# A change to a kernel

A Trainium2 kernel in Tile. Each change is traced through the code before it is run; then its result is given, and at the end why.

## The inputs

From the reference program:

~~~python
D_MODEL = 1024
BATCH = 1
SEQ = 2048
DEPTH = 1
N_MIXERS = 2
N_MEM = 256
MEM_HEADS = 4
MEM_HD = 64
SB_HEADS = 12
SB_HD = 64
SB_BLOCK = 128
HG_HEADS = 6
HG_DK = 128
HG_DV = 128
HG_CHUNK = 64
D_FF = 4 * D_MODEL
D_MIX = SB_HEADS * SB_HD + MEM_HEADS * MEM_HD
SB_PROJ = 3 * SB_HEADS * SB_HD + MEM_HEADS * MEM_HD
HG_PROJ = 2 * HG_HEADS * HG_DK + 2 * HG_HEADS * HG_DV + MEM_HEADS * MEM_HD
N_LAYERS_A = (DEPTH + N_MIXERS - 1) // N_MIXERS
N_LAYERS_B = (DEPTH + N_MIXERS - 2) // N_MIXERS
DN_ALPHA = (2 * DEPTH) ** 0.25
DN_BETA = (8 * DEPTH) ** -0.25
LN_EPS = 1e-5
RMS_EPS = 1e-6
kernel_name = "hybrid_stickbreak_hgrn2_memxattn_deepnorm"
_drawn_inputs = setup_inputs
def setup_inputs(seed: int = 0) -> dict:
    key = jax.random.key(seed)
    ks = jax.random.split(key, 16)
    d_hg = HG_HEADS * HG_DK
    nrm = jax.random.normal
    return {
        "x": nrm(ks[0], (BATCH, SEQ, D_MODEL), jnp.float32),
        "mem": nrm(ks[1], (BATCH, N_MEM, D_MODEL), jnp.float32),
        "w_in_sb": nrm(ks[2], (N_LAYERS_A, D_MODEL, SB_PROJ), jnp.float32) * D_MODEL ** -0.5,
        "w_in_hg": nrm(ks[3], (N_LAYERS_B, D_MODEL, HG_PROJ), jnp.float32) * D_MODEL ** -0.5,
        "w_mem_kv": nrm(ks[4], (DEPTH, D_MODEL, 2 * MEM_HEADS * MEM_HD), jnp.float32) * D_MODEL ** -0.5,
        "lower_bounds": 1.0 + 0.1 * nrm(ks[5], (DEPTH, d_hg), jnp.float32),
        "hg_norm_g": 1.0 + 0.05 * nrm(ks[6], (N_LAYERS_B, HG_HEADS * HG_DV), jnp.float32),
        "w_out": nrm(ks[7], (DEPTH, D_MIX, D_MODEL), jnp.float32) * (D_MIX ** -0.5 * DN_BETA),
        "ln_mix_g": 1.0 + 0.05 * nrm(ks[8], (DEPTH, D_MODEL), jnp.float32),
        "ln_mix_b": 0.02 * nrm(ks[9], (DEPTH, D_MODEL), jnp.float32),
        "w_up": nrm(ks[10], (DEPTH, D_MODEL, D_FF), jnp.float32) * D_MODEL ** -0.5,
        "w_down": nrm(ks[11], (DEPTH, D_FF, D_MODEL), jnp.float32) * (D_FF ** -0.5 * DN_BETA),
        "ln_ffn_g": 1.0 + 0.05 * nrm(ks[12], (DEPTH, D_MODEL), jnp.float32),
        "ln_ffn_b": 0.02 * nrm(ks[13], (DEPTH, D_MODEL), jnp.float32),
    }
def setup_inputs(seed=0):
    import zlib
    import numpy as np
    out = dict(_drawn_inputs(seed))
    spreads = {}
    factors = {'ln_mix_b': 2.728, 'ln_ffn_b': 2.755}
    for name, (base, spread) in spreads.items():
        noise = np.random.default_rng([zlib.crc32(name.encode()), seed]).standard_normal(out[name].shape)
        drawn = base * np.exp(spread * noise) if base else spread * noise
        out[name] = __import__('jax').numpy.asarray(drawn.astype(out[name].dtype))
    for name, factor in factors.items():
        out[name] = (out[name] * factor).astype(out[name].dtype)
    return out
~~~

## The kernel

This version passes the check below.

~~~python
import math
from contextlib import ExitStack, nullcontext
import concourse.bass as bass
import concourse.tile as tile
from concourse import mybir
from concourse.masks import make_identity
from concourse._compat import with_exitstack
F32 = mybir.dt.float32
F16 = mybir.dt.float16
BF16 = mybir.dt.bfloat16
AF = mybir.ActivationFunctionType
ALU = mybir.AluOpType
AX = mybir.AxisListType
P = 128
C = 512
HD = 64
ALPHA = 2.0 ** 0.25
EPS = 1e-5
SX = 2.0 ** 5
SW = 2.0 ** 11
SP = 2.0 ** 14
SH = 2.0 ** 2
SD = 2.0 ** 12
ISQ = 1.0 / SW
SCORE = HD ** -0.5 / (SX * SX)
ISSUE = mybir.DependencyInfo(mybir.DependencyClass.NoSync, mybir.DependencyReason.DATA)
MASKED = -(2.0 ** 66)
@with_exitstack
def trunk_layer(ctx: ExitStack, tc: tile.TileContext, x, mem, w_in, w_kv, w_out,
                g1, b1, w_up, w_down, g2, b2, out):
    nc = tc.nc
    V, A, G, T = nc.vector, nc.scalar, nc.gpsimd, nc.tensor
    S, D = x.shape
    KT = D // P
    NM = mem.shape[0]
    NMB = NM // P
    MF = w_kv.shape[1] // 2
    SBW = (w_in.shape[1] - MF) // 3
    NP = SBW // P
    MP = MF // P
    NKO = w_out.shape[0] // P
    FF = w_up.shape[1]
    NF = FF // P
    NT = S // P
    NC = S // C
    TB = C // P
    NH = D // C
    HB = KT // 2
    sb = ctx.enter_context(tc.tile_pool(name="sb", bufs=1))
    banks = ExitStack()
    pools = {}
    def open_banks(**bufs):
        banks.close()
        pools["ps"] = banks.enter_context(tc.tile_pool(name="ps", bufs=1, space=bass.MemoryType.PSUM))
        pools["bufs"] = bufs
    ctx.callback(banks.close)
    open_banks(z=4, pt=1, av=1, pj=2)
    dr = ctx.enter_context(tc.tile_pool(name="dr", bufs=1, space=bass.MemoryType.DRAM))
    DMA_DIAG = (2, 3)
    BUFS = dict(X=16, g=15, st=3, ws=5, et=7, p2=6, tt=2, pw=4)
    def sbt(tag, shape, dt, name):
        return sb.tile(shape, dt, tag=tag, name=name, bufs=BUFS[tag])
    def pst(tag, name):
        return pools["ps"].tile([P, C], F32, tag=tag, name=name, bufs=pools["bufs"][tag])
    free_banks = [("pj",)]
    bank_i = [0]
    def pst_any(name):
        bank_i[0] += 1
        return pst(free_banks[0][bank_i[0] % len(free_banks[0])], name)
    idf = sb.tile([P, P], F32, name="idf")
    make_identity(nc, idf)
    idb = sb.tile([P, P], BF16, name="idb")
    make_identity(nc, idb)
    mask = sb.tile([P, P], BF16, name="mask")
    G.memset(mask, MASKED)
    G.affine_select(out=mask, in_=mask, pattern=[[1, P]], compare_op=ALU.is_ge, fill=0.0,
                    base=0, channel_multiplier=-1)
    zero = sb.tile([P, 1], F32, name="zero")
    V.memset(zero, 0.0)
    hot = [0]
    clock = [None]
    due = {}
    def later(n, fn):
        if clock[0] is None:
            fn()
        else:
            due.setdefault(clock[0] + n, []).append(fn)
    def run(work):
        for _ in work:
            pass
    def split_w(w, src, scale, on_pool):
        if on_pool:
            V.tensor_scalar(src, src, scale, None, ALU.mult)
            V.tensor_copy(w[:, 0, :], src)
            G.tensor_tensor(w[:, 1, :], src, w[:, 0, :], ALU.subtract)
        else:
            A.activation(w[:, 0, :], src, AF.Copy, scale=scale)
            V.scalar_tensor_tensor(w[:, 1, :], src, scale, w[:, 0, :], ALU.mult, ALU.subtract)
        return w
    def early():
        return tc.high_priority() if hot[0] else nullcontext()
    W = {}
    def load_w(key, src, shape, n, tag="ws"):
        s = sbt("st", shape, F32, f"s{key}")
        w = sbt(tag, [P, 2, D], F16, f"w{key}")
        W[key] = w
        with early():
            nc.sync.dma_start(s, src)
        flat = s if len(shape) == 2 else s.rearrange("p k f -> p (k f)")
        def high():
            with early():
                A.activation(w[:, 0, :], flat, AF.Copy, scale=SW)
                later(1, low)
        def low():
            with early():
                V.scalar_tensor_tensor(w[:, 1, :], flat, SW, w[:, 0, :], ALU.mult, ALU.subtract)
        later(n, high)
    def load_cols(w, c0, key, n=3):
        load_w(key, w[:, c0:c0 + P].rearrange("(k p) f -> p k f", p=P), [P, KT, P], n)
    def cols(key):
        return W[key].rearrange("p j (k f) -> p j k f", f=P)
    def split_ps(hi, lo, src, scale):
        with early():
            A.activation(hi, src, AF.Copy, scale=scale)
            V.scalar_tensor_tensor(lo, src, scale, hi, ALU.mult, ALU.subtract)
    xT = {}
    def make_xT(store, src_tiles, c, nm):
        for h in range(2):
            for j in range(2):
                t = sbt("X", [P, HB, C], F16, f"{nm}{j}{c}_{h}")
                for k in range(HB):
                    store[c, j, h * HB + k] = t[:, k, :]
            for k in range(h * HB, (h + 1) * HB):
                pt = pst(("pt", "z")[k % 2], f"xt{c}_{k}")
                for i in range(TB):
                    T.transpose(pt[:, i * P:(i + 1) * P], src_tiles[i][:, k * P:(k + 1) * P], idf)
                split_ps(store[c, 0, k], store[c, 1, k], pt, SX)
    def xs(store, c, j, k, sl=slice(0, C)):
        return store[c, j, k][:, sl]
    PASSES = ((0, 0), (0, 1), (1, 0))
    mT = []
    kvm = []
    def mem_load():
        kvm.append(sbt("g", [P, 2, 2 * MP * NM], F16, "kvm"))
        memt = []
        for m in range(NMB):
            t = sbt("st", [P, D], F32, f"mem{m}")
            nc.sync.dma_start(t, mem[m * P:(m + 1) * P, :])
            memt.append(t)
        mT.extend(sbt("ws", [P, KT, NM], F16, f"mT{j}") for j in range(2))
        for k2 in range(KT // 2):
            pt = pst(("pt", "z")[k2 % 2], f"mt{k2}")
            for kk in range(2):
                for m in range(NMB):
                    T.transpose(pt[:, kk * NM + m * P:kk * NM + (m + 1) * P],
                                memt[m][:, (2 * k2 + kk) * P:(2 * k2 + kk + 1) * P], idf)
            ptv = pt.rearrange("p (k m) -> p k m", m=NM)
            split_ps(mT[0][:, 2 * k2:2 * k2 + 2, :], mT[1][:, 2 * k2:2 * k2 + 2, :], ptv, SX)
    def km():
        return kvm[0][:, 0].rearrange("p (h j m) -> p h j m", j=2, m=NM)
    def vm():
        return kvm[0][:, 1].rearrange("p (m h j f) -> p m h j f", m=NMB, h=MP, j=2)
    def mem_keys(hp, wt):
        wt = cols(wt)
        pp = pst_any(f"kmp{hp}")
        n = 0
        for k in range(KT):
            for a, b in PASSES:
                T.matmul(pp[:, :NM], lhsT=wt[:, a, k, :], rhs=mT[b][:, k, :], start=n == 0, stop=n == 3 * KT - 1)
                n += 1
        split_ps(km()[:, hp, 0, :], km()[:, hp, 1, :], pp[:, :NM], ISQ)
    def mem_values(hp, wt):
        wt = cols(wt)
        pp = pst_any(f"vmp{hp}")
        for m in range(NMB):
            n = 0
            for k in range(KT):
                for a, b in PASSES:
                    T.matmul(pp[:, m * P:(m + 1) * P], lhsT=mT[b][:, k, m * P:(m + 1) * P], rhs=wt[:, a, k, :],
                             start=n == 0, stop=n == 3 * KT - 1)
                    n += 1
        ppv = pp[:, :NM].rearrange("p (m f) -> p m f", m=NMB)
        split_ps(vm()[:, :, hp, 0, :], vm()[:, :, hp, 1, :], ppv, ISQ)
    kv_work = [(mem_keys, hp, hp * P, f"wkm{hp}") for hp in range(MP)]
    kv_work += [(mem_values, hp, MF + hp * P, f"wvm{hp}") for hp in range(MP)]
    def load_x(c):
        xtile = []
        for i in range(c * TB, (c + 1) * TB):
            t = sbt("g", [P, D], F32, f"x{i}")
            nc.sync.dma_start(t, x[i * P:(i + 1) * P, :])
            xtile.append(t)
        make_xT(xT, xtile, c, "xT")
    def proj_cols(key, c, pp):
        wt = cols(key)
        n = 0
        for a, b in PASSES:
            for k in range(KT):
                T.matmul(pp, lhsT=wt[:, a, k, :], rhs=xs(xT, c, b, k), start=n == 0, stop=n == 3 * KT - 1)
                n += 1
                yield C
    def evict(hi, lo, pp):
        def high():
            A.activation(hi, pp, AF.Copy, scale=ISQ)
            later(1, lambda: V.scalar_tensor_tensor(lo, pp, ISQ, hi, ALU.mult, ALU.subtract))
        later(1, high)
    def q_chunk(key, c, name):
        pp = pst_any("p" + name)
        if c % 2 == 0:
            two = sbt("g", [P, 2, 2, C], F16, name)
            for d in range(2):
                qq[f"{key}_{c + d}"] = two[:, d]
        q = qq[name]
        yield from proj_cols(key, c, pp)
        evict(q[:, 0, :], q[:, 1, :], pp)
    def score_pair(banks, q, i, keys, stop=True):
        for n, (a, b) in enumerate(PASSES):
            for h in range(2):
                rows = slice(h * HD, (h + 1) * HD)
                T.matmul(banks[h], lhsT=q[rows, a, i * P:(i + 1) * P], rhs=keys(b)[rows], start=n == 0,
                         stop=stop and n == 2)
    kept_mix = {}
    mix = [dr.tile([TB, P, NKO, 2, P], F16, name=f"mix{c}") for c in range(NC)]
    def store_mix(av, c, ko, name, end=None):
        last = c == NC - 1 and end is not None and ko >= NP - 2
        t = sbt("tt" if last else "p2", [P, TB, 2, P], F16, name)
        if last:
            kept_mix[ko] = t
        avv = av.rearrange("p (t n) -> p t n", n=P)
        def store():
            nc.sync.dma_start(mix[c][:, :, ko, :, :].rearrange("t p j n -> p t j n"), t)
        if end is None:
            split_ps(t[:, :, 0, :], t[:, :, 1, :], avv, 1.0 / SP)
            store()
            return
        o = sbt("et", [P, TB, P], F32, "o" + name)
        V.scalar_tensor_tensor(o, avv, 1.0 / SP, end[:, :, None].broadcast_to([P, TB, P]), ALU.mult, ALU.add)
        def high():
            A.activation(t[:, :, 0, :], o, AF.Copy)
            (V if ko in kept_mix else G).tensor_tensor(t[:, :, 1, :], o, t[:, :, 0, :], ALU.subtract)
            if ko not in kept_mix:
                later(1, store)
        later(1, high)
    def turn(dst, w, name):
        n = w.shape[1] // P
        src = w.rearrange("p (n s) -> p n s", s=P)
        t = sbt("p2", [P, 2 * TB, P], F16, name)
        hi, lo = t[:, 0:2 * n:2, :], t[:, 1:2 * n:2, :]
        A.activation(hi, src, AF.Copy)
        G.tensor_tensor(lo, src, hi, ALU.subtract)
        nc.sync.dma_start(dst[:, :2 * n, :], t[:, :2 * n, :].rearrange("p n s -> p (n s)"), transpose=True)
    def turn_short(dsts, ws, name):
        n = ws[0].shape[1] // P
        pt = pst("pt", "p" + name)
        for h in range(2):
            for i in range(n):
                T.transpose(pt[:, (h * n + i) * P:(h * n + i + 1) * P], ws[h][:, i * P:(i + 1) * P], idf)
        def split():
            for h in range(2):
                ptv = pt[:, h * n * P:(h + 1) * n * P].rearrange("p (n s) -> p n s", s=P)
                split_ps(dsts[h][:, 0:2 * n:2, :], dsts[h][:, 1:2 * n:2, :], ptv, 1.0)
        later(1, split)
    def av_step(av, vv, pT, i0, first, last):
        for n, (a, b) in enumerate(PASSES):
            for h in range(2):
                T.matmul(av[h * HD:(h + 1) * HD, i0 * P:].rearrange("p (t n) -> p t n", n=P), lhsT=vv(h, a),
                         rhs=pT(h, b)[:, i0:, :], start=first and n == 0, stop=last and n == 2)
    def mem_attend():
        for hp in range(MP):
            load_cols(w_in, 3 * SBW + hp * P, f"qm{hp}")
            for c in range(NC):
                run(q_chunk(f"qm{hp}", c, f"qm{hp}_{c}"))
                q = qq[f"qm{hp}_{c}"]
                pT = sbt("pw", [P, TB, 2 * TB, P], F16, f"pm{hp}_{c}")
                zs = [pst("z", f"zm{hp}_{c}_{n}") for n in range(4)]
                for i in range(TB):
                    score_pair([zs[i // 2 * 2 + h][:, i % 2 * NM:(i % 2 + 1) * NM] for h in range(2)], q, i,
                               lambda j: km()[:, hp, j, :])
                for n in range(4):
                    i0, h = n // 2 * 2, n % 2
                    zv = zs[n].rearrange("p (h m) -> p h m", h=2)
                    mx = sb.tile([P, 2], F32, name="mx", bufs=4)
                    V.tensor_reduce(mx, zv, axis=AX.X, op=ALU.max)
                    nmx = sb.tile([P, 2], F32, name="nmx", bufs=4)
                    V.tensor_scalar(nmx, mx, -SCORE, None, ALU.mult)
                    e = sbt("et", [P, C], F32, f"em{hp}_{c}_{n}")
                    sm = sb.tile([P, 2], F32, name="sm", bufs=4)
                    for i in range(2):
                        A.activation(e[:, i * NM:(i + 1) * NM], zv[:, i, :], AF.Exp, bias=nmx[:, i:i + 1],
                                     scale=SCORE, accum_out=sm[:, i:i + 1])
                    rs = sb.tile([P, 2], F32, name="rs", bufs=4)
                    V.reciprocal(rs, sm)
                    V.tensor_scalar(rs, rs, SP, None, ALU.mult)
                    t = sbt("p2", [P, 2, 2 * NMB, P], F16, f"w{hp}_{c}_{n}")
                    for i in range(2):
                        ei = e[:, i * NM:(i + 1) * NM].rearrange("p (n s) -> p n s", s=P)
                        hi, lo = (t[:, i, j::2, :] for j in range(2))
                        A.activation(hi, ei, AF.Identity, scale=rs[:, i:i + 1])
                        V.scalar_tensor_tensor(lo, ei, rs[:, i:i + 1], hi, ALU.mult, ALU.subtract)
                    for i in range(2):
                        nc.sync.dma_start(pT[:, i0 + i, 2 * NMB * h:2 * NMB * (h + 1), :],
                                          t[:, i].rearrange("p n s -> p (n s)"), transpose=True)
                av = pst("av", f"avm{hp}_{c}")
                for m in range(NMB):
                    av_step(av, lambda h, j: vm()[:, m, hp, j, h * HD:(h + 1) * HD],
                            lambda h, j: pT[:, :, 2 * (h * NMB + m) + j, :], 0, m == 0, m == NMB - 1)
                store_mix(av, c, NP + hp, f"mm{hp}_{c}")
                yield
    kk, qq, vv, vend = {}, {}, {}, {}
    def proj_v(p, c):
        if c == 0:
            vend[p] = sb.tile([P, NC * TB], F32, name="vend", bufs=3)
        if c % 2 == 0:
            vv[p, c // 2] = sbt("g", [P, 2, 2, TB, P], F16, f"v{p}_{c}")
        ends, to = vend[p], vv[p, c // 2][:, c % 2]
        pp = pst_any(f"vp{p}_{c}")
        yield from proj_cols(f"v{p}", c, pp)
        d = sbt("et", [P, C], F32, f"vd{p}_{c}")
        df = sbt("et", [P, C], F32, f"ve{p}_{c}")
        def copy():
            A.activation(d, pp, AF.Copy, scale=ISQ)
            A.activation(ends[:, c * TB:(c + 1) * TB], d[:, P - 1::P], AF.Copy)
            if c:
                A.activation(df[:, 0:1], d[:, 0:1], AF.Identity, bias=ends[:, c * TB - 1:c * TB], scale=-1.0)
            else:
                A.activation(df[:, 0:1], d[:, 0:1], AF.Copy, scale=-1.0)
            later(1, diff)
        def diff():
            V.tensor_tensor(df[:, 1:], d[:, :C - 1], d[:, 1:], ALU.subtract)
            later(1, split)
        def split():
            t = sbt("tt", [P, 2, C], F16, f"vt{p}_{c}")
            A.activation(t[:, 0, :], df, AF.Copy)
            G.tensor_tensor(t[:, 1, :], df, t[:, 0, :], ALU.subtract)
            later(1, lambda: nc.sync.dma_start(to.rearrange("p j t n -> p (j t) n"),
                                               t.rearrange("p j c -> p (j c)"), transpose=True))
        later(1, copy)
    def proj_k(p, c):
        if c == 0:
            kk[p] = [sbt("g", [P, S], F16, f"k{p}_{j}") for j in range(2)]
        pp = pst_any(f"kp{p}_{c}")
        yield from proj_cols(f"k{p}", c, pp)
        hi, lo = (kk[p][j][:, c * C:(c + 1) * C] for j in range(2))
        evict(hi, lo, pp)
    def proj_q(p, c):
        yield from q_chunk(f"q{p}", c, f"q{p}_{c}")
    class Score:
        def __init__(self, p, c, pc, h, i):
            self.p, self.c, self.pc, self.h, self.i = p, c, pc, h, i
            self.diag = pc == c
            self.W = (i + 1) * P if self.diag else C
            self.name = f"{p}_{c}_{pc}_{i}_{h}"
    def score(pair):
        t = pair[0]
        for u in pair:
            u.z = pst("z", "z" + u.name)
        score_pair([u.z[:, :t.W] for u in pair], qq[f"q{t.p}_{t.c}"], t.i,
                   lambda j: kk[t.p][j][:, t.pc * C:t.pc * C + t.W], not t.diag)
        if t.diag:
            for u in pair:
                T.matmul(u.z[:, t.W - P:t.W], lhsT=idb, rhs=mask, start=False, stop=True)
    def stay(pair):
        for t in pair:
            A.activation(t.z[:, :t.W], t.z[:, :t.W], AF.Sigmoid, scale=-SCORE)
    carries = {}
    def scan(pair):
        for t in pair:
            t.e = sbt("et", [P, C], F32, "e" + t.name)
            init = SP if t.diag else carries[t.p, t.c, t.pc + 1][:, t.i, t.h:t.h + 1]
            V.tensor_tensor_scan(t.e[:, t.W - 1::-1], t.z[:, t.W - 1::-1], zero[:, 0:1].broadcast_to([P, t.W]), init,
                                 ALU.mult, ALU.add)
    weights = {}
    def spread(pair):
        t = pair[0]
        key = t.p, t.c, t.pc
        if t.i == 0:
            carries[key] = sb.tile([P, TB, 2], F32, name="carry", bufs=3)
            for h in range(2):
                weights[key, h] = sbt("pw", [P, TB, 2 * TB, P], F16, f"w{t.p}_{t.c}_{t.pc}_{h}")
        if t.diag and t.i not in DMA_DIAG:
            turn_short([weights[key, h][:, t.i] for h in range(2)], [u.e[:, :t.W] for u in pair], "t" + t.name)
        for u in pair:
            if not t.diag or t.i in DMA_DIAG:
                turn(weights[key, u.h][:, t.i], u.e[:, :t.W], "t" + u.name)
            if t.pc > 0:
                A.activation(carries[key][:, t.i, u.h:u.h + 1], u.e[:, 0:1], AF.Copy)
    sums = {}
    def gather(p, c, pc, sblk):
        if pc == c and sblk == 0:
            sums[p, c] = pst("av", f"av{p}_{c}")
        vt = vv[p, pc // 2]
        av_step(sums[p, c], lambda h, j: vt[:, pc % 2, j, sblk, h * HD:(h + 1) * HD],
                lambda h, j: weights[(p, c, pc), h][:, :, 2 * sblk + j, :],
                sblk if pc == c else 0, pc == c and sblk == 0, pc == 0 and sblk == TB - 1)
        if pc == 0 and sblk == TB - 1:
            later(1, lambda: store_mix(sums[p, c], c, p, f"m{p}_{c}", vend[p][:, c * TB:(c + 1) * TB]))
    SHARE = (0.62, 0.89, 0.78, 0.96), 1.0
    OWN = (3100, 4300, 2200, 2500), 1800
    VALUES = 4200, 6500
    BEHIND = 4
    def attention(segments, tail):
        first = nc.cur_bb.bb.instructions[-1] if nc.cur_bb.bb.instructions else None
        steps, starts = [], {}
        for blocks, done, units in segments:
            mine = [[Score(p, c, pc, h, i) for h in range(2)] for p, c in blocks for pc in range(c, -1, -1)
                    for i in range(TB)]
            starts[len(steps)] = units, len(mine), done
            steps += mine
        N = len(steps)
        share = [SHARE[0][t.i] if t.diag else SHARE[1] for t, _ in steps]
        own = [OWN[0][t.i] if t.diag else OWN[1] for t, _ in steps]
        for n, (t, _) in enumerate(steps):
            if t.i == TB - 1 and n + 1 + BEHIND < N:
                own[n + 1 + BEHIND] += VALUES[0] if t.diag else VALUES[1]
        def deal(begin, count, total):
            mine = range(begin, begin + count)
            low, high = 0, 10 * (total + sum(own))
            for _ in range(60):
                rate = (low + high) / 2
                parts = [max(0, rate * share[n] - own[n]) for n in mine]
                low, high = (rate, high) if sum(parts) < total else (low, rate)
            return [sum(parts[:k + 1]) for k in range(count)]
        work, spent, total = None, 0, 0
        for n in range(-1, N + BEHIND + 3):
            clock[0] = n
            if n in starts:
                if work is not None:
                    run(work)
                units, count, done = starts[n]
                begin, spent, total = n, 0, sum(k for k, _ in units)
                plan = deal(n, count, total / done)
                work = (cost for _, u in units for cost in u())
            for fn in due.pop(n, []):
                fn()
            if n + 1 < N:
                score(steps[n + 1])
                stay(steps[n + 1])
            if 0 <= n < N:
                scan(steps[n])
            if 0 <= n - 1 < N:
                spread(steps[n - 1])
                t = steps[n - 1][0]
                if t.i == TB - 1:
                    for sblk in range(TB):
                        later(BEHIND, lambda t=t, sblk=sblk: gather(t.p, t.c, t.pc, sblk))
            if work is not None:
                while spent < min(total, plan[min(n - begin, len(plan) - 1)]):
                    cost = next(work, None)
                    if cost is None:
                        spent = total
                        break
                    spent += cost
                if n >= N:
                    run(work)
            if n == N:
                tail()
        n += 1
        while due:
            clock[0] = n
            for fn in due.pop(n, []):
                fn()
            n += 1
        clock[0] = None
        ins = nc.cur_bb.bb.instructions
        last = {}
        on = first is None
        for i in ins:
            if on and i.engine in ENGINES:
                if i.engine in last:
                    tc.add_manual_dep(i, last[i.engine].name, ISSUE, reason="in order")
                last[i.engine] = i
            on = on or i is first
    gb = {}
    def load_gb(g, b, tiles):
        for nm, t, k in (("g", g, 0), ("b", b, 1)):
            for n in range(NH):
                gb[nm, n] = tiles[n][k]
                nc.sync.dma_start(gb[nm, n], t[n * C:(n + 1) * C].rearrange("(o d) -> o d", o=1).broadcast_to([P, C]))
    def ln_stats(mv, r, name):
        st = sb.tile([P, NH, 6], F32, name="lnst", bufs=3)
        for n in range(NH):
            V.bn_stats(st[:, n, :], r[:, n * C:(n + 1) * C])
        V.bn_aggr(mv, st)
    def ln_rstd(mv, n, eps):
        ve = sb.tile([P, TB], F32, name="lnve", bufs=4)[:, :n]
        V.tensor_scalar(ve, mv[:, :, 1], eps, None, ALU.add)
        sd = sb.tile([P, TB], F32, name="lnsd", bufs=4)[:, :n]
        A.activation(sd, ve, AF.Sqrt)
        rs = sb.tile([P, TB], F32, name="lnrs", bufs=4)[:, :n]
        V.reciprocal(rs, sd)
        t = sb.tile([P, TB], F32, name="lnt", bufs=4)[:, :n]
        V.tensor_tensor(t, rs, rs, ALU.mult)
        V.tensor_tensor(t, t, ve, ALU.mult)
        V.tensor_scalar(t, t, -0.5, 1.5, ALU.mult, ALU.add)
        V.tensor_tensor(rs, rs, t, ALU.mult)
        return rs
    def ln_apply(r, mean, rstd, late, then=None):
        nb = sb.tile([P, 1], F32, name="lnnb", bufs=4)
        V.tensor_scalar(nb, mean, rstd, -1.0, ALU.mult, ALU.mult)
        def scale():
            A.activation(r, r, AF.Identity, bias=nb, scale=rstd)
            later(1, gains)
        def gains():
            for n in range(NH):
                sl = r[:, n * C:(n + 1) * C]
                G.tensor_tensor(sl, sl, gb["g", n], ALU.mult)
            later(1, shifts)
        def shifts():
            for n in range(NH):
                sl = r[:, n * C:(n + 1) * C]
                (G if late > n else V).tensor_tensor(sl, sl, gb["b", n], ALU.add)
            if then is not None:
                then()
        later(1, scale)
    acc = {}
    x1 = dr.tile([NT, P, D], F32, name="x1")
    mixed = {}
    moments = {}
    def out_proj_load(tb, tag="st"):
        c, i = divmod(tb, TB)
        mt = sbt(tag, [P, NKO, 2, P], F16, f"mx{tb}")
        if c == NC - 1:
            nc.sync.dma_start(mt[:, :NP - 2], mix[c][i][:, :NP - 2])
            nc.sync.dma_start(mt[:, NP:], mix[c][i][:, NP:])
        else:
            nc.sync.dma_start(mt, mix[c][i])
        mixed[tb] = mt
        acc[tb] = sbt("X" if tb < NT // 2 else "g", [P, D], F32, f"acc{tb}")
        nc.sync.dma_start(acc[tb], x[tb * P:(tb + 1) * P, :])
    def out_proj(tb, n):
        c, i = divmod(tb, TB)
        mt, a = mixed[tb], acc[tb]
        pp = pst_any(f"op{tb}_{n}")
        m = 0
        if c < NC - 1:
            order = [(k, ab) for ab in PASSES for k in range(NKO)]
        else:
            order = [(k, ab) for ks in ((*range(NP, NKO), *range(NP - 1)), (NP - 1,)) for ab in PASSES for k in ks]
        for k, (ka, kb) in order:
            lhs = kept_mix[k][:, i, ka, :] if c == NC - 1 and NP - 2 <= k < NP else mt[:, k, ka, :]
            T.matmul(pp, lhsT=lhs, rhs=W[f"o{k}"][:, kb, n * C:(n + 1) * C], start=m == 0, stop=m == 3 * NKO - 1)
            m += 1
            yield C
        def add():
            sl = a[:, n * C:(n + 1) * C]
            with early():
                V.scalar_tensor_tensor(sl, sl, ALPHA * SX * SW, pp, ALU.mult, ALU.add)
            if n == NH - 1:
                later(1, stats)
        def stats():
            if i == 0:
                moments[c] = sb.tile([P, TB, 2], F32, name="mv", bufs=2)
            ln_stats(moments[c][:, i, :], a, f"s{tb}")
            if i == TB - 1:
                later(1, norm)
        def norm():
            rs = ln_rstd(moments[c], TB, EPS * (SX * SW) ** 2)
            for j in range(TB):
                later(1 + j, lambda j=j: apply(j, rs))
        def apply(j, rs):
            t = c * TB + j
            keep_rows = (lambda: nc.sync.dma_start(x1[t], acc[t])) if t >= NT // 2 else None
            ln_apply(acc[t], moments[c][:, j, 0:1], rs[:, j:j + 1], 0, keep_rows)
        later(1, add)
    GROUP = 2
    LEAD = 0.1
    SINGLE = 2
    NFP = FF // (2 * P)
    A11, A12, A22, S1, S2, S3, S4 = range(7)
    B11, B21, B22, T1, T2, T3, T4 = range(7)
    A21, B12 = S1, T1
    def split_sb(hi, lo, src, scale):
        with early():
            A.activation(hi, src, AF.Copy, scale=scale)
            V.scalar_tensor_tensor(lo, src, scale, hi, ALU.mult, ALU.subtract)
    def left_operands(half, rows, bank, tiles):
        c0, c1 = 2 * half, 2 * half + 1
        turn = [0]
        for n, s in enumerate((A11, S2, S1, A12, S3, A22, S4)):
            nm = f"op{half}_{s}"
            if n % 2:
                tiles[s] = sbt("pw", [P, TB, 2 * HB, P], F16, nm)
            else:
                tiles[s] = [sbt("g", [P, TB, HB, P], F16, f"{nm}_{j}") for j in range(2)]
        def put(s, i, src):
            if isinstance(tiles[s], list):
                turn[0] += 1
                pt = pst(bank[turn[0] % len(bank)], f"ot{half}_{s}_{i}")
                for k in range(HB):
                    T.transpose(pt[:, k * P:(k + 1) * P], src[:, k * P:(k + 1) * P], idf)
                split_ps(tiles[s][0][:, i], tiles[s][1][:, i], pt.rearrange("p (k n) -> p k n", n=P), SX)
                return
            t = sbt("p2", [P, 2, C], F16, f"ot{half}_{s}_{i}")
            split_sb(t[:, 0], t[:, 1], src, SX)
            with early():
                nc.sync.dma_start(tiles[s][:, i], t.rearrange("p j c -> p (j c)"), transpose=True)
        for i in range(TB):
            a0, a1 = rows(c0, i), rows(c1, i)
            tmp = [sbt(tag, [P, C], F32, f"os{half}_{i}_{n}") for n, tag in enumerate(("et",) * 4)]
            put(A11, i, a0[:, :C])
            with early():
                V.tensor_tensor(tmp[0], a1[:, :C], a1[:, C:], ALU.add)
                V.tensor_tensor(tmp[1], tmp[0], a0[:, :C], ALU.subtract)
            put(S2, i, tmp[1])
            put(S1, i, tmp[0])
            put(A12, i, a0[:, C:])
            with early():
                G.tensor_tensor(tmp[2], a0[:, :C], a1[:, :C], ALU.subtract)
            put(S3, i, tmp[2])
            put(A22, i, a1[:, C:])
            with early():
                G.tensor_tensor(tmp[3], a0[:, C:], tmp[1], ALU.subtract)
            put(S4, i, tmp[3])
            yield
    def operand(tiles, s, j, k):
        return tiles[s][j][:, :, k, :] if isinstance(tiles[s], list) else tiles[s][:, :, j * HB + k, :]
    kept = {}
    def keep(key, t, shape):
        kept[key] = dr.tile(shape, F16, name="kept" + "_".join(map(str, key)))
        nc.sync.dma_start(kept[key], t)
    def right_sums(b11, b12, b21, b22, view, name):
        def diff(x, y, n):
            t = view(sbt("p2", [P, C], F32, f"t{n}_{name}"))
            G.tensor_tensor(t, x, y, ALU.subtract)
            return t
        t1 = diff(b12, b11, 1)
        t2 = diff(b22, t1, 2)
        t3 = diff(b22, b12, 3)
        t4 = diff(b21, t2, 4)
        return t1, t2, t3, t4
    def up_right(fp, nm):
        raw = []
        for i in range(2):
            t = sbt("st", [P, HB, 2 * P], F32, f"wu{nm}_{i}")
            nc.sync.dma_start(t, w_up[i * HB * P:(i + 1) * HB * P, fp * 2 * P:(fp + 1) * 2 * P]
                              .rearrange("(k p) f -> p k f", p=P))
            raw.append(t)
        b11, b12 = raw[0][:, :, :P], raw[0][:, :, P:]
        b21, b22 = raw[1][:, :, :P], raw[1][:, :, P:]
        t1, t2, t3, t4 = right_sums(b11, b12, b21, b22, lambda t: t.rearrange("p (k f) -> p k f", f=P), nm)
        def right(key, *srcs):
            n = len(srcs)
            t = sbt("ws" if n == 2 else "p2", [P, n, 2, HB, P], F16, f"rt{nm}")
            for i, s in enumerate(srcs):
                split_sb(t[:, i, 0], t[:, i, 1], s, SW)
            keep(("up", fp, key), t, [P, n, 2, HB, P])
            return [t[:, i] for i in range(n)]
        r11, rt2 = right(0, b11, t2)
        rt1, r21 = right(1, t1, b21)
        rt3, rt4 = right(2, t3, t4)
        r22, = right(3, b22)
        return r11, rt2, rt1, r21, rt3, rt4, r22
    def up(half, fp, ops, hl, wr, g, plain):
        nm = f"{half}_{fp}"
        if half:
            def right(i, n):
                t = sbt("ws" if n == 2 else "p2", [P, n, 2, HB, P], F16, f"rt{nm}")
                nc.sync.dma_start(t, kept["up", fp, i])
                return [t[:, i] for i in range(n)]
            r11, rt2 = right(0, 2)
            rt1, r21 = right(1, 2)
            rt3, rt4 = right(2, 2)
            r22, = right(3, 1)
        else:
            r11, rt2, rt1, r21, rt3, rt4, r22 = up_right(fp, nm)
        def prod(bank, s, r, start):
            bv = bank.rearrange("p (t n) -> p t n", n=P)
            n = 0
            for a, b in PASSES:
                for k in range(HB):
                    T.matmul(bv, lhsT=r[:, a, k, :], rhs=operand(ops, s, b, k), start=start and n == 0,
                             stop=n == 3 * HB - 1, skip_group_check=not start)
                    n += 1
        def activate(t, s, src=None):
            A.activation(t, t if src is None else src, AF.Relu, scale=math.sqrt(SH) / (SX * SW))
            if s is not None:
                A.activation(hl[s][:, g, 0, :], t, AF.Square)
            A.activation(t, t, AF.Square)
            if s is not None:
                V.tensor_tensor(hl[s][:, g, 1, :], t, hl[s][:, g, 0, :], ALU.subtract)
        def put(s, t):
            split_sb(hl[s][:, g, 0, :], hl[s][:, g, 1, :], t, 1.0)
        def sums(h11, h12, h21, h22):
            s1 = sbt("et", [P, C], F32, f"s1_{nm}")
            V.tensor_tensor(s1, h21, h22, ALU.add)
            put(S1, s1)
            s2 = sbt("et", [P, C], F32, f"s2_{nm}")
            V.tensor_tensor(s2, s1, h11, ALU.subtract)
            put(S2, s2)
            V.tensor_tensor(h21, h11, h21, ALU.subtract)
            put(S3, h21)
            V.tensor_tensor(h12, h12, s2, ALU.subtract)
            put(S4, h12)
        ba = pst("bk", f"upa{nm}")
        bb = pst("bk", f"upb{nm}")
        bc = pst("bk", f"upc{nm}")
        prod(ba, A11, r11, True)
        u1 = sbt("et", [P, C], F32, f"u1_{nm}")
        A.activation(u1, ba, AF.Copy)
        prod(bb, S2, rt2, True)
        u2 = sbt("et", [P, C], F32, f"u2_{nm}")
        V.tensor_tensor(u2, bb, u1, ALU.add)
        prod(bc, S1, rt1, True)
        u3 = sbt("et", [P, C], F32, f"u3_{nm}")
        V.tensor_tensor(u3, bc, u1, ALU.add)
        prod(ba, A12, r21, False)
        h11 = sbt("et", [P, C], F32, f"r_{nm}")
        activate(h11, A11, ba)
        prod(bb, S3, rt3, False)
        V.tensor_tensor(u3, bb, u3, ALU.add)
        prod(bc, S4, r22, False)
        V.tensor_tensor(u2, bc, u2, ALU.add)
        prod(bb, A22, rt4, False)
        V.tensor_tensor(u1, bb, u1, ALU.add)
        activate(u3, A22)
        activate(u1, A21 if plain else None)
        activate(u2, A12)
        if not plain:
            sums(h11, u2, u1, u3)
        if half:
            return
        rows = []
        for f in range(2 * fp, 2 * fp + 2):
            t = sbt("st", [P, D], F32, f"wd{nm}_{f}")
            nc.sync.dma_start(t, w_down[f * P:(f + 1) * P, :])
            rows.append(t)
        b11, b12, b21, b22 = (r[:, n * C:(n + 1) * C] for r in rows for n in range(2))
        ts = (b12,) if plain else right_sums(b11, b12, b21, b22, lambda t: t, "d" + nm)
        for s, t in zip((B11, B21, B22, T1, T2, T3, T4), (b11, b21, b22) + ts):
            split_sb(wr[s][:, g, 0, :], wr[s][:, g, 1, :], t, SD)
            keep(("down", fp, s), wr[s][:, g], [P, 2, C])
    def down(half, n, hl, wr, first, plain):
        c0, c1 = 2 * half, 2 * half + 1
        done = []
        def prod(i, bank, s, r, start):
            m = 0
            for g in range(n):
                for a, b in PASSES:
                    mm = T.matmul(bank, lhsT=hl[s][:, g, a, i * P:(i + 1) * P], rhs=wr[r][:, g, b, :],
                                  start=start and m == 0, stop=m == 3 * n - 1, skip_group_check=not start)
                    if plain and start and m == 0 and len(done) > 3:
                        tc.add_manual_dep(mm.ins, done[-4].ins.name, ISSUE, reason="bank by bank")
                    m += 1
            done.append(mm)
        def add(i, c, h, t, u):
            sl = acc[c * TB + i][:, h * C:(h + 1) * C]
            if first:
                V.scalar_tensor_tensor(sl, sl, ALPHA * SH * SD, t, ALU.mult, ALU.add)
            else:
                V.tensor_tensor(sl, sl, t, ALU.add)
            if u is not None:
                G.tensor_tensor(sl, sl, u, ALU.add)
        if plain:
            for i in range(TB):
                for c, ak in ((c0, (A11, A12)), (c1, (A21, A22))):
                    for h, bk in enumerate(((B11, B21), (B12, B22))):
                        bank = pst("bk", f"dn{half}_{i}_{c}_{h}")
                        prod(i, bank, ak[0], bk[0], True)
                        prod(i, bank, ak[1], bk[1], False)
                        add(i, c, h, bank, None)
                    yield
            return
        for i0 in range(0, TB, 2):
            two = (i0, i0 + 1)
            ba, bb, bc, u1, u2, u3 = {}, {}, {}, {}, {}, {}
            for i in two:
                ba[i] = pst("bk", f"dna{half}_{i}")
                prod(i, ba[i], A11, B11, True)
                u1[i] = sbt("tt", [P, C], F32, f"v1_{half}_{i}")
                A.activation(u1[i], ba[i], AF.Copy)
            for i in two:
                prod(i, ba[i], A12, B21, False)
                add(i, c0, 0, ba[i], None)
            for i in two:
                bb[i] = pst("bk", f"dnb{half}_{i}")
                prod(i, bb[i], S2, T2, True)
                u2[i] = sbt("et", [P, C], F32, f"v2_{half}_{i}")
                V.tensor_tensor(u2[i], bb[i], u1[i], ALU.add)
            for i in two:
                bc[i] = pst("bk", f"dnc{half}_{i}")
                prod(i, bc[i], S1, T1, True)
                add(i, c1, 1, bc[i], None)
            for i in two:
                prod(i, bb[i], S3, T3, False)
                u3[i] = sbt("et", [P, C], F32, f"v3_{half}_{i}")
                V.tensor_tensor(u3[i], bb[i], u1[i], ALU.add)
                sl = acc[c1 * TB + i][:, C:]
                G.tensor_tensor(sl, sl, u3[i], ALU.add)
            for i in two:
                prod(i, bc[i], S4, B22, False)
                add(i, c0, 1, bc[i], u2[i])
            for i in two:
                prod(i, bb[i], A22, T4, False)
                add(i, c1, 0, bb[i], u1[i])
            yield
            yield
    def finish(tbs):
        n = len(tbs)
        mv = sb.tile([P, 2, 2], F32, name="mv2", bufs=3)[:, :n]
        for j, tb in enumerate(tbs):
            ln_stats(mv[:, j, :], acc[tb], f"f{tb}")
        rs = ln_rstd(mv, n, EPS * (SH * SD) ** 2)
        for j, tb in enumerate(tbs):
            a = acc[tb]
            if tb < NT // 2 or tb % TB < TB - 1:
                ln_apply(a, mv[:, j, 0:1], rs[:, j:j + 1], 2 if tb < NT // 2 else 1)
                nc.sync.dma_start(out[tb * P:(tb + 1) * P, :], a)
                continue
            for h in range(NH):
                sl = a[:, h * C:(h + 1) * C]
                V.scalar_tensor_tensor(sl, sl, mv[:, j, 0:1], gb["g", h], ALU.subtract, ALU.mult)
                V.scalar_tensor_tensor(sl, sl, rs[:, j:j + 1], gb["b", h], ALU.mult, ALU.add)
                nc.sync.dma_start(out[tb * P:(tb + 1) * P, h * C:(h + 1) * C], sl)
    def fill(units, n):
        while n > 0 and units:
            try:
                next(units[0])
                n -= 1
            except StopIteration:
                units.pop(0)
    UNIT = 3 * KT * C
    ENGINES = {e.engine for e in (V, A, G, T, nc.sync)}
    def unit(fn, *args):
        return UNIT, lambda: fn(*args)
    def once(fn, *args):
        def go():
            fn(*args)
            return iter(())
        return 0, go
    def qkv_load(p, what):
        return once(load_cols, w_in, {"q": 0, "k": SBW, "v": 2 * SBW}[what] + p * P, f"{what}{p}")
    def out_load(k):
        return once(load_w, f"o{k}", w_out[k * P:(k + 1) * P, :], [P, D], 3, "X")
    def out_units(tbs):
        units = []
        for tb in tbs:
            units += [once(out_proj_load, tb), unit(out_proj, tb - 1, 0), unit(out_proj, tb - 1, 1)]
        return units
    mem_load()
    for c in range(NC):
        if c < len(kv_work):
            fn, hp, c0, nm = kv_work[c]
            load_cols(w_kv, c0, nm)
            fn(hp, nm)
        load_x(c)
    for k, what in enumerate("vkq"):
        load_cols(w_in, (2 * SBW, SBW, 0)[k], f"{what}0")
    members = mem_attend()
    free_banks[0] = ("pj", "pj", "pt")
    for c in range(NC):
        for _ in range(2):
            next(members, None)
        for fn in (proj_v, proj_k, proj_q):
            run(fn(0, c))
    free_banks[0] = ("pj",)
    for what in "vkq":
        load_cols(w_in, {"q": 0, "k": SBW, "v": 2 * SBW}[what] + P, f"{what}1")
    segments = []
    for p in range(NP - 2):
        if p < NP - 3:
            units = [unit(proj_v, p + 1, c) for c in range(NC)]
            units += [unit(fn, p + 1, c) for c in range(NC) for fn in (proj_k, proj_q)]
            if p < NP - 4:
                loads = [qkv_load(p + 2, w) for w in "vkq"]
            else:
                loads = [qkv_load(p + 2, "v"), qkv_load(p + 3, "v")]
        else:
            units = [unit(proj_v, q, c) for q in (p + 1, p + 2) for c in range(NC)]
            units += [unit(fn, q, c) for c in range(2) for q in (p + 1, p + 2) for fn in (proj_k, proj_q)]
            loads = []
            units[4:4] = [qkv_load(p + 1, "k"), qkv_load(p + 1, "q")]
            units[8:8] = [qkv_load(p + 2, "k"), qkv_load(p + 2, "q")]
        for k, load in enumerate(loads):
            units.insert(len(units) - len(loads) + k, load)
        segments.append(([(p, c) for c in range(NC)], 0.95, units))
    a, b = NP - 2, NP - 1
    def kq(p, c):
        return [unit(fn, p, c) for fn in (proj_k, proj_q)]
    def gamma():
        gbt = [sbt("ws", [P, D], F32, f"gb1_{n}") for n in range(NH)]
        load_gb(g1, b1, [(t[:, :C], t[:, C:]) for t in gbt])
    outs = {c: [[once(out_proj_load, tb), unit(out_proj, tb, 0), unit(out_proj, tb, 1)]
                for tb in range(c * TB, (c + 1) * TB)] for c in range(NC - 1)}
    flat = []
    for c in range(NC - 1):
        for load, u0, u1 in outs[c]:
            flat.append([load, u0, u1])
    seq = []
    for j, (load, u0, u1) in enumerate(flat):
        ahead = [flat[j + 1][0]] if j + 1 < len(flat) else []
        seq += ahead + [u0, u1]
    def take(n):
        got, out = 0, []
        while seq and (got < n or seq[0][0] == 0):
            got += seq[0][0] > 0
            out.append(seq.pop(0))
        return out
    def among(units, k):
        return [u for j, unit in enumerate(units) for u in (unit, out_load(k + 2 * j), out_load(k + 2 * j + 1))]
    segments.append(([(a, 0), (b, 0)], 0.9, among(kq(a, 2), 0)))
    segments.append(([(a, 1), (b, 1)], 0.95, among(kq(b, 2), 4) + kq(a, 3)[:1] + [flat[0][0]] + kq(a, 3)[1:] + take(2)))
    segments.append(([(a, 2), (b, 2)], 0.95, kq(b, 3) + [once(gamma)] + take(8)))
    final = take(14)
    final[-1:-1] = [once(out_proj_load, (NC - 1) * TB + i, "ws" if i < TB - 1 else "st") for i in range(TB)]
    segments.append(([(a, 3), (b, 3)], 0.95, final))
    lastly = [out_proj((NC - 1) * TB + i, n) for i in range(TB) for n in range(NH)]
    def tail():
        free_banks[0] = ("z",)
        for work in lastly[:4]:
            for _ in range(3 * (NKO - 1)):
                next(work)
    attention(segments, tail)
    ops = {}
    hot[0] = 1
    fill([left_operands(0, lambda c, i: acc[c * TB + i], ("pt", "pj", "pj"), ops)], 99)
    hot[0] = 0
    for work in lastly:
        run(work)
    open_banks(bk=8)
    gbs = sbt("pw", [P, 4, C], F32, "gb2")
    def x1_rows(c, i):
        t = sbt("st", [P, D], F32, f"xr{c}_{i}")
        nc.sync.dma_start(t, x1[c * TB + i])
        return t
    for half in range(NC // 2):
        if half == 0:
            load_gb(g2, b2, [(gbs[:, 0], gbs[:, 1]), (gbs[:, 2], gbs[:, 3])])
        for f0 in range(0, NFP, GROUP):
            fps = range(f0, min(f0 + GROUP, NFP))
            hl = [sbt("X", [P, GROUP, 2, C], F16, f"hl{half}_{f0}_{s}") for s in range(7)]
            wr = [sbt("g", [P, GROUP, 2, C], F16, f"wr{half}_{f0}_{s}") for s in range(7)]
            last = fps[-1] == NFP - 1
            if half:
                for s in (B11, B21, B22, T1) if last else range(7):
                    for g, fp in enumerate(fps):
                        nc.sync.dma_start(wr[s][:, g], kept["down", fp, s])
            for g, fp in enumerate(fps):
                up(half, fp, ops, hl, wr, g, last)
                if half > 0 and fp == 0:
                    for tb in range(2 * half * TB, 2 * (half + 1) * TB):
                        if tb % 2 == 0:
                            finish([tb - 2 * TB, tb - 2 * TB + 1])
                        acc[tb] = sbt("X", [P, D], F32, f"acc{tb}")
                        nc.sync.dma_start(acc[tb], x1[tb])
            work = down(half, len(fps), hl, wr, f0 == 0, last)
            behind = None
            if last and half + 1 < NC // 2:
                ops = {}
                behind = left_operands(half + 1, x1_rows, ("bk",), ops)
            for n, _ in enumerate(work):
                i = n // 2
                if behind:
                    if n % 2:
                        next(behind)
                elif last:
                    with tc.high_priority():
                        if i >= SINGLE:
                            finish([(2 * half + n % 2) * TB + i])
                        elif n % 2:
                            finish([(2 * half + 1) * TB + i, 2 * half * TB + i])
            if behind:
                fill([behind], 99)
_INS = ['x', 'mem', 'w_in_sb', 'w_mem_kv', 'w_out', 'ln_mix_g', 'ln_mix_b', 'w_up', 'w_down', 'ln_ffn_g', 'ln_ffn_b']
_OUTS = [((1, 2048, 1024), 'float32')]
def kernel(**inputs):
    import numpy as _np
    import concourse.bacc as _bacc
    import concourse.tile as _tile
    from concourse import mybir as _mybir
    from concourse.bass_utils import run_bass_kernel_spmd as _run
    nc = _bacc.Bacc("TRN2", target_bir_lowering=False, num_devices=1, dynamic_dma_scratch_size=1024)
    arrays, args = {}, []
    for name in _INS:
        a = _np.ascontiguousarray(inputs[name])
        arrays[f"in_{name}_dram"] = a
        args.append(nc.dram_tensor(f"in_{name}_dram", a.shape, _mybir.dt.from_np(a.dtype), kind="ExternalInput").ap())
    for i, (shape, dtype) in enumerate(_OUTS):
        dt = _mybir.dt.from_np(_np.dtype(dtype))
        args.append(nc.dram_tensor(f"out_{i}_dram", shape, dt, kind="ExternalOutput").ap())
    with _tile.TileContext(nc, schedule_with_timeline_sim=True) as tc:
        trunk_layer(tc, *[a[0] for a in args])
    r = _run(nc, [arrays], core_ids=[0])
    got = tuple(r.results[0][f"out_{i}_dram"] for i in range(len(_OUTS)))
    return got[0]
~~~

## The check

Each version is built for the chip and then run in the instruction-level simulator with its race detector on. The run must end, and the outputs must be finite and agree with the reference within bounds. A version can fail by a data race, a semaphore race, a deadlock, NaN or inf, wrong values, a read of memory that it has not written, or a refusal by the build. The simulator fills memory that was never written with NaN and refuses most reads of bytes that still belong to an earlier tile. Tile gives a tile its slot at its first write; tiles of one tag take their slots in the order in which the code first writes them, while other ready work may be reordered; a deadlock over slots is found when the kernel is built.

## Change 1, to the kernel above

~~~diff
--- before.py
+++ after.py
@@ -115,7 +115,7 @@
             with early():
                 V.scalar_tensor_tensor(w[:, 1, :], flat, SW, w[:, 0, :], ALU.mult, ALU.subtract)
         later(n, high)
-    def load_cols(w, c0, key, n=3):
+    def load_cols(w, c0, key, n=6):
         load_w(key, w[:, c0:c0 + P].rearrange("(k p) f -> p k f", p=P), [P, KT, P], n)
     def cols(key):
         return W[key].rearrange("p j (k f) -> p j k f", f=P)
@@ -829,7 +829,7 @@
     def qkv_load(p, what):
         return once(load_cols, w_in, {"q": 0, "k": SBW, "v": 2 * SBW}[what] + p * P, f"{what}{p}")
     def out_load(k):
-        return once(load_w, f"o{k}", w_out[k * P:(k + 1) * P, :], [P, D], 3, "X")
+        return once(load_w, f"o{k}", w_out[k * P:(k + 1) * P, :], [P, D], 6, "X")
     def out_units(tbs):
         units = []
         for tb in tbs:
~~~

### Trace

1. Diff.
 - Hunk 1: `load_cols` default `n` goes 3 to 6. Staging tag `st` (3 slots) is held longer; the `ws` halves are written later.
 - Hunk 2: `out_load` goes 3 to 6, same `st` staging, destination tag `X`. No shapes or indices change.

2. Mechanism. `nc.sync.dma_start(s, src)` is emitted at clock L, `high` (ScalarE) at L+6, and `low` (VectorE, last reader of `s`) at L+7; formerly L+3 and L+4. Each clock emits due functions, score/stay of n+1, scan of n, spread of n-1, then work. After `attention`, `add_manual_dep(... "in order")` fixes the order on every engine, sync included.

3. Is a weight read before it is written? The tightest case is `v4`, loaded in segment p=2 after 10 units (122880). Total 147456/0.95 = 155217 gives a rate near 7666; the plan is 120021 at relative step 32 and 125887 at 33. Load 33, high 39, low 40. The next segment starts at 40, and `due.pop(n)` precedes its work. This closes.

4. Segment p=3, rate near 9219. `k4,q4` load at step 11, `k5,q5` at 17. `q5` needs the `st` slot of `k4`, freed at 18. `k4` is first read at 21 (low 18), `k5` at 25 (low 24). Closes, with a one-clock sync stall.

5. Segment 4, clocks renumbered from 0. Steps 0-7 are diagonal; `own` is 9600, 4300, 2200, 2500 twice. Total 24576/0.9 = 27307, rate 8613, plan 0, 3366, 7884, 13653, 13653, 17019, 21537, 27307. Unit one (12288) is passed at clock 3: o0, o1 load. Spent equals total at clock 7, so o2, o3 load through `run(work)` at clock 8. Lows are at 10 and 15.

6. Segment 5 starts at clock 8: steps 8-11 diagonal, 12-15 off-diagonal. Six units: 73728/0.95 = 77608. `own[8]` is 7300 and `own[12]` 6000 through `VALUES`; rate is (77608+43100)/13.26 = 9103. The plan at clocks 8 to 13 is 0, 3802, 8702, 14941, 18044, 25347. o4, o5 load at clock 11; o6, o7 at clock 13, since 25347 exceeds 24576.

7. `st` slots. o3 and o4 take those of o0 and o1, freed at 10. o5 (clock 11) waits for o2's low at 15. o6 waits for o3's low at 15. o7, emitted at 13, waits until one of o4, o5, o6 is released: the earliest low is at 18, after `high` at 17. Formerly that low was at 15.

8. Does the o5 wait close a cycle? Behind it on sync before ScalarE clock 14 are spreads of steps 11 and 12: four `p2` tiles of six. The store of (4,0) is emitted at clock 11, before o5. ScalarE reaches o2's `high` at 14. It closes.

9. Does the o7 wait close a cycle? (5,0): spread of step 7 at clock 8, gather at 12, `store_mix` at 13, ScalarE write of its `p2` tile at 14, store DMA at 15, behind o7. Steps 13, 14, 15 use `turn`, two `p2` tiles each, at clocks 14, 15, 16; their transposing DMAs also follow o7. That is 1+2+2+2 = 7 tiles against `p2=6`.

10. At clock 16 the second `turn` of step 15 cannot get its first write, `A.activation(hi, src, AF.Copy)`. A slot comes only from a sync DMA behind o7. o7 needs VectorE `low` of o4 or o5, which needs ScalarE `high` at clock 17, behind the blocked write. The cycle is ScalarE, sync, VectorE, ScalarE, with no other releaser. The "in order" edges of step 2 fix the order on sync too, so the later sync DMAs cannot pass o7.

11. Old count: o4's low at 15 needs `high` at 14; only spreads of clocks at or before 13 precede it, and none follows o7. This agrees with the passing kernel.

12. Remaining place: `out_proj(0,0)` starts at clock 19. o7's high is at 19 and low at 20; clock 19 deals 12 matmuls, reaching only the low halves of o0-o3. No early read.

13. Forecast: the slot cycle of step 10 follows from fixed engine orders and is certain, so it should be found at build. No earlier read fault was found.

Verdict before the run: it deadlocks (chance of passing: 4 in 100).

### Result

The version deadlocked.

~~~text
DeadlockException: Deadlock detected!
Tile so7_9368 (needed by I-9370, InstDMACopy from kernel.py::108) is waiting for a slot of tag 'st' of pool 'sb' (bufs=3); all of that tag's slots are held by so4_9254, so5_9257, so6_9365.
Tile t4_1_0_3_1_9509 (needed by I-9510, InstActivation from kernel.py::248) is waiting for a slot of tag 'p2' of pool 'sb' (bufs=6); all of that tag's slots are held by m5_0_9324, t4_1_0_1_0_9393, t4_1_0_1_1_9397, t4_1_0_2_0_9435, t4_1_0_2_1_9439, t4_1_0_3_0_9505.
Tile pt5_1_1_1_0_9569 (needed by I-9570, InstMatmult from kernel.py::256) is waiting for a slot of tag 'pt' of pool 'ps' (bufs=1); all of that tag's slots are held by pt5_1_1_0_0_9535.
If the tiles on a line above must be live at the same time, raise bufs= for their tag or give some of them another tag.
  line 979, in kernel: with _tile.TileContext(nc, schedule_with_timeline_sim=True) as tc:
~~~

## Trying a fix

Step 10 found this fault: `so7_9368` is its staging wait for `o7`, with `so4`, `so5` and `so6` in the 3 `st` slots, and `t4_1_0_3_1_9509` its seventh `p2` tile against 6. The repair must emit `o4`'s `high` before that write; only `out_load` needs a shorter delay.

~~~diff
--- before.py
+++ after.py
@@ -830,5 +830,5 @@
         return once(load_cols, w_in, {"q": 0, "k": SBW, "v": 2 * SBW}[what] + p * P, f"{what}{p}")
     def out_load(k):
-        return once(load_w, f"o{k}", w_out[k * P:(k + 1) * P, :], [P, D], 6, "X")
+        return once(load_w, f"o{k}", w_out[k * P:(k + 1) * P, :], [P, D], 4, "X")
     def out_units(tbs):
         units = []
~~~

With 4, `o4` and `o5` reach `high` at clock 15 and `low` at 16. Only three `p2` tiles then wait behind `o7`, so its slot comes free. `acc0`, loaded at clock 15, still follows the `X` writes of `o4` and `o5`; a delay of 5 would reverse that order. `o7`'s `low` at 18 precedes `out_proj` at 19. The risk is a later slot wait from the retained delay of 6 in `load_cols`, hidden so far. Chance of passing: 87 in 100.

The patched version passed the check.

The run confirms that a delay of 4 in `out_load`, with 6 kept in `load_cols`, builds and agrees with the reference; the patched version was not run on a chip. The patch cures the fault and adds no order, giving up two of the three clocks added to `out_load`. It does not test a delay of 5, or the `load_cols` hunk alone. The risk that the try names has no place left: the last `load_cols` calls, for `k5` and `q5`, come in segment p=3, and their staging tiles are released before `o0` is loaded.

## Why change 1 failed

The rule that decides is that a slot wait closes a cycle when its releaser stands, in a fixed engine order, behind work that itself waits on the blocked queue. The "in order" edges in `attention` fix that order, and the build reports the cycle. Before the change, the delay of 3 put the releasing `high` at clock 14, ahead of the ScalarE write that lacks a slot at 16.

On a chip. The build stops while the instructions are being ordered, so no program exists and nothing reaches a chip.

The trace in hindsight. The deciding steps that hold are 9 and 10: the count of tiles queued behind the staging load, and the order of ScalarE that keeps the releaser away. Step 7 supplies the slot account under them.

The patched version keeps `load_cols` at 6, which is consistent with steps 3 and 4. The trace did not mention the `pt` line; it is a consequence, because the split that would free that bank is stuck behind the same ScalarE write. Step 12's order at a delay of 6 was not run, since the build stopped. Step 3 is wrong to call `v4` the tightest case over all weights: by step 12, `o7`'s `high` at clock 19 is read in that same clock, while the plan deals no work at clock 40, so `v4` is first read at 41.

To carry over. When a delay before a staging tile's last reader grows and engine order is fixed, count the tiles of other tags whose releasing DMAs queue behind the staging load that waits for that tile's slot. Compare that count with their slots at the clock where the reader finally comes.
